# A change to a kernel

A Trainium2 kernel in raw Bass. Each change is traced through the code before it is run; then its result is given, and at the end why.

## The inputs

From the reference program:

~~~python
D_MODEL = 1024
BATCH = 1
SEQ = 256
DEPTH = 2
CHUNK = 64
EPS = 1e-6
CONV_CH = D_MODEL // 2
CONV_WIDTH = 31
GLA_HEADS = 4
GLA_DK = D_MODEL // 16
GLA_DV = D_MODEL // 8
GLA_GATE_RANK = 16
GLA_GATE_TAU = 16.0
FOX_HEADS = 16
FOX_HD = D_MODEL // FOX_HEADS
Q_BLOCK = 128
PEER_HEADS = 8
PEER_NKEYS = 128
PEER_N = PEER_NKEYS * PEER_NKEYS
PEER_QDIM = 256
PEER_TOPK = 16
PEER_TOKEN_BLOCK = 128
EVEN_IN = 2 * CONV_CH + 2 * GLA_HEADS * GLA_DK + 2 * GLA_HEADS * GLA_DV + GLA_GATE_RANK
ODD_IN = 3 * FOX_HEADS * FOX_HD + FOX_HEADS
DEPTH_2 = 1
N_Q_HEADS = 8
N_KV_HEADS = 2
HEAD_DIM = 64
Q_GROUP = N_Q_HEADS // N_KV_HEADS
ATT_WIDTH = N_Q_HEADS * HEAD_DIM
KV_WIDTH = N_KV_HEADS * HEAD_DIM
WINDOW = 128
ATT_BLOCK = 128
SGU_WIDTH = D_MODEL // 2
SGU_GROUPS = 8
SGU_GROUP_DIM = SGU_WIDTH // SGU_GROUPS
SGU_CHUNK = 128
N_BRANCHES = 2
IN_WIDTH = ATT_WIDTH + 2 * KV_WIDTH + 2 * SGU_WIDTH + N_BRANCHES * D_MODEL
D_FF = 256 * ((8 * D_MODEL // 3 + 255) // 256)
def setup_inputs(seed=0):
    out = dict(first_inputs(seed))
    for name, value in second_inputs(seed + 1).items():
        if name != "x":
            out[name + "_2"] = value
    return out
def setup_inputs(seed=0):
    import zlib
    import numpy as np
    out = dict(_drawn_inputs(seed))
    spreads = {}
    factors = {'ev_conv_ln_b': 4.533,
     'ev_gate_b': 2.918,
     'od_q_norm_g': 4.445,
     'od_k_norm_g': 4.658,
     'ffn_norm': 3.79,
     'q_norm_2': 8.0,
     'k_norm_2': 8.0,
     'sinks_2': 115.264,
     'sgu_norm_2': 5.371,
     'conv_b_2': 4.786,
     'b_s_2': 3.157,
     'ffn_norm_2': 2.836}
    for name, (base, spread) in spreads.items():
        noise = np.random.default_rng([zlib.crc32(name.encode()), seed]).standard_normal(out[name].shape)
        drawn = base * np.exp(spread * noise) if base else spread * noise
        out[name] = jnp.asarray(drawn.astype(out[name].dtype))
    for name, factor in factors.items():
        out[name] = (out[name] * factor).astype(out[name].dtype)
    return out
~~~

## The kernel

This version passes the check below. Parts that the changes do not touch are left out, as marked.

~~~python
from contextlib import ExitStack
import numpy as np
import concourse.bass as bass
from concourse import mybir
F32 = mybir.dt.float32
F32R = mybir.dt.float32r
BF16 = mybir.dt.bfloat16
F16 = mybir.dt.float16
I32 = mybir.dt.int32
U16 = mybir.dt.uint16
U32 = mybir.dt.uint32
ALU = mybir.AluOpType
ACT = mybir.ActivationFunctionType
AX = mybir.AxisListType
P = 128
T = 256
TB = T // P
D = 1024
KC = D // P
# ... lines 20 to 22 left out
RING = 3
BODY = 6
GROUP_T = 8
QUAD = 4
UNITS = 3
PIECE = 1024
# ... lines 29 to 31 left out
CC = CONV_CH // P
GH, DK, DV, CHUNK, RANK, TAU = 4, 64, 128, 64, 16, 16.0
NCH = T // CHUNK
LEVELS = [32, 16, 8, 4, 2, 1]
# ... lines 36 to 44 left out
G_EV, G_PEER0, G_OD, G_PEER1, G_MIX2, G_FFN2 = range(6)
NORMS = 6
def build(nc, a, out):
    ctx = ExitStack()
    with ctx:
# ... lines 50 to 53 left out
        bank = [ctx.enter_context(nc.psum_tensor(f"bank{i}", [P, 512], F32)) for i in range(8)]
        big = sb("big", [P, 128 * T])
        ring = sb("ring", [P, RING, PIECE])
# ... lines 57 to 61 left out
        one = sb("one", [P, 1])
        ones = one[:, :].to_broadcast([P, P])
# ... lines 64 to 66 left out
        gains = sb("gains", [P, NORMS * KC])
# ... lines 68 to 79 left out
        by_token = big[:, 24576:24576 + TB * D]
# ... lines 81 to 92 left out
        def carve(n, size=1):
            at = cursor[0]
            cursor[0] += n
            assert cursor[0] <= 27904, cursor
            return big[:, at:at + n]
        rt, rr = (big[:, 27904 + i * T:27904 + (i + 1) * T] for i in range(2))
        rr_and_tokens, rr_tokens = big[:, 27904 + T:27904 + 2 * T + TB], big[:, 27904 + 2 * T:27904 + 2 * T + TB]
        sq = big[:, 28672:28672 + KC * T]
# ... lines 101 to 104 left out
        xv, sqv = b3(xT[:, :], KC), b3(sq, KC)
# ... lines 106 to 111 stand in the diff
        cw, cb, lng, lnb = ev_small[:, 0:o], ev_small[:, o:o + 4], ev_small[:, o + 4:o + 8], ev_small[:, o + 8:o + 12]
# ... lines 113 to 120 left out
        e_q, e_k, e_r = carve(2 * T), carve(2 * T), carve(4 * T)
        e_v = carve(TB * GH * DV)
        e_glr = carve(T)
        at_zb = cursor[0]
# ... lines 125 to 132 stand in the diff
        e_o, e_osq, e_orr = carve(4 * T), carve(4 * T), carve(4 * T)
        e_y = carve(KC * T)
        e_mask = carve(7 * P).bitcast(I32)
        e_si, e_ti, e_xr = carve(P).bitcast(I32), carve(P).bitcast(I32), carve(2 * P).bitcast(I32)
# ... lines 137 to 182 left out
        f_half = [sco[:, j * T:(j + 1) * T] for j in range(BODY)]
# ... lines 184 to 190 stand in the diff
            key_scored scores_out gate_shifted gate_exped slots_ready slots_turned turned
            quadrupled matched first_hot second_hot gates_spread gated pool_step dve_step act_step
            ev_z_ready ev_z_in ev_z_log ev_o_log ln_log ev_decay_part ev_fade
            ev_expb ev_expk ev_dif ev_difexp ev_qk_level ev_level ev_level_in ev_kdec ev_kdec_turned ev_kdt
            ev_gate ev_r ev_chunk_sums ev_states ev_o ev_o_out ev_o_sq ev_o_sum ev_o_root ev_y
            conv_input conv_step taps_laid conv_mixed ln_sum ln_centred ln_sq ln_var ln_root ln_normed ev_ya
# ... lines 197 to 200 left out
            sgu_mixed sgu_y merged_out merged ff_half ff_in ff_last ff_silu ff_z ff_gated ff_tap""".split()
# ... lines 202 to 210 stand in the diff
                ("od_in_c", "od_in", 11, POOL), ("od_out", "od_out", 8, POOL),
                ("wq1", "wq1", 16, POOL), ("u1", "u1", HALF, POOL), ("u1b", "u1", HALF, DVE),
                ("v1", "v1", HALF, DVE), ("v1b", "v1", HALF, DVE),
# ... lines 214 to 228 stand in the diff
        of_u = [starts[f"u{layer}"] for layer in range(2)]
# ... lines 230 to 242 left out
        def _(sp):
# ... lines 244 to 276 left out
                    load(piece(at + j), k0 + j)
# ... lines 278 to 284 stand in the diff
                    sp.dma_start(o_fb[:, 0:1], a["od_fb"]).then_inc(g["od_tables_loaded"], 16)
                    sp.dma_start(keysb, a["keys1"]).then_inc(g["keys_loaded"], 16)
                if name == "sb_in":
                    sp.wait_ge(g["x_ready"], 4 * 4)
                    sp.dma_start(s_ws, a["sb_ws"]).then_inc(g["sb_tables_loaded"], 16)
                    sp.dma_start(s_bs, a["sb_bs"]).then_inc(g["sb_tables_loaded"], 16)
                    sp.dma_start(s_norm, a["sb_norm"]).then_inc(g["sb_tables_loaded"], 16)
                    sp.dma_start(f_cw, a["ff_cw"]).then_inc(g["sb_tables_loaded"], 16)
                    sp.dma_start(f_cb, a["ff_cb"]).then_inc(g["sb_tables_loaded"], 16)
            for j in range(4):
                sp.wait_ge(g["x_ready"], 4 * 5 + j + 1)
                sp.dma_start(out[:, j * 512:(j + 1) * 512], xT[:, j * 512:(j + 1) * 512]).then_inc(g["stored"], 16)
            sp.wait_ge(g["stored"], 64)
        @block.gpsimd
        def _(pool):
            steps = [0]
            def step(ins):
                steps[0] += 1
                ins.then_inc(g["pool_step"], 1)
            def settle():
                pool.wait_ge(g["pool_step"], steps[0])
# ... lines 306 to 318 left out
            step(pool.memset(b3(e_reset, NCH)[:, :, 0:1], 0.0))
# ... lines 320 to 326 stand in the diff
                count, t0 = 2 * (T // GROUP_T) * layer + m, i * (3 * GROUP_T) + (m % (T // GROUP_T)) * GROUP_T
# ... lines 328 to 330 left out
                for rows, at, n in ((e_rows, 0, 2), (g_parts[:, :], 2, PARTS)):
                    for r in range(n):
                        v = rows[:, r * T:(r + 1) * T][:, bass.ds(t0, GROUP_T)].rearrange("p (t o) -> p t o", o=1)
                        last = pool.tensor_copy(dst[:, at + r], v.to_broadcast([P, GROUP_T, QUAD]))
                last.then_inc(g["quadrupled"], 1)
            def lows(name, first, end):
                k0 = starts[name] + first
                loops = (end - first) // BODY
# ... lines 339 to 355 stand in the diff
                lows(f"u{layer}", 0, HALF)
# ... lines 357 to 380 left out
                else:
# ... lines 382 to 395 left out
                    pool.wait_ge(g["sb_tables_loaded"], 16 * 5)
# ... lines 397 to 402 left out
                    lows("sb_ab", 0, 8)
                    lows("sb_out", 0, 8)
                    lows("up", 0, 4)
        @block.scalar
        def _(act):
            n, u = [0], [0]
            nh = [0]
# ... lines 410 to 421 stand in the diff
                    act.wait_ge(g["pieces_used"], n[0])
                for j in range(4):
                    ready(j)
                    A(xh[:, 2 * j:2 * j + 2, :], b3(src[:, j * 512:(j + 1) * 512], 2), ACT.Copy).then_inc(g["x_hi_done"], 1)
            def raw_norm(k, each, units):
                def square(j):
                    act.wait_ge(g["x_ready"], 4 * (k - 1) + j + 1)
                    A(sq[:, j * 512:(j + 1) * 512], xT[:, j * 512:(j + 1) * 512], ACT.Square).then_inc(g["norm_squared"], 1)
# ... lines 430 to 516 left out
            def lay_taps(count):
                for w in range(laid[0], min(laid[0] + count, CONV_W)):
                    A(tap_diag[w], ident[:, :], ACT.Copy, scale=cw[:, w * CC + CC - 1:w * CC + CC]).then_inc(g["taps_laid"], 1)
                laid[0] += count
            nc.scalar.preload_act_table_set(LN_EXP)
            highs(1)
            act.wait_ge(g["gains_loaded"], 16)
            for j in range(4):
                act.wait_ge(x_quarter[j], 16)
                for c in (2 * j, 2 * j + 1):
                    last = A(xh[:, c, :], xv[:, c, :], ACT.Copy, scale=gains[:, G_EV * KC + c:G_EV * KC + c + 1])
                last.then_inc(g["ev_raw_hi"], 1)
# ... lines 529 to 571 stand in the diff
                act.wait_ge(g["units_out"], 7 + j)
                for b in range(TB):
# ... lines 574 to 584 stand in the diff
            for r in range(2):
                act.wait_ge(g["ev_o"], r + 1)
# ... lines 587 to 593 stand in the diff
            A(e_r, e_r, ACT.Silu).then_inc(g["ev_r"], 1)
            nc.scalar.preload_act_table_set(LN_EXP)
            highs(24)
            def y_high(j):
                A(xh[:, 2 * j:2 * j + 2, :], b3(e_y[:, j * 512:(j + 1) * 512], 2), ACT.Copy).then_inc(g["x_hi_done"], 1)
            act.wait_ge(g["pieces_used"], 21)
# ... lines 600 to 602 left out
            highs(25)
            act.wait_ge(g["ln_centred"], 4)
            A(e_sq2, e_xc, ACT.Square).then_inc(g["ln_sq"], 1)
            highs(26)
            act.wait_ge(g["ln_var"], 1)
            roots([(e_mu[:, 0:T], bank[7][:, 0:T])], CONV_CH, "ln_log", "ln_root", 0)
            nc.scalar.preload_act_table(ACT.Silu)
            act.wait_ge(g["ln_normed"], 1)
            for c in range(CC):
                A(e_y[:, (4 + c) * T:(5 + c) * T], e_xn[:, c * T:(c + 1) * T], ACT.Silu, bias=lnb[:, c:c + 1],
                  scale=lng[:, c:c + 1]).then_inc(g["ev_ya"], 1)
# ... lines 614 to 618 left out
            highs(n[0] + 2)
            def experts(layer):
                raw_norm(1 + 2 * layer, True, 8)
                for s in range(8):
                    act.wait_ge(g["key_scored"], 8 * layer + s + 1)
                    A(sco[:, s * 512:(s + 1) * 512], bank[4 + s % 4][:, :], ACT.Copy).then_inc(g["scores_out"], 1)
# ... lines 625 to 800 left out
            def last_tap(m, i=0):
# ... lines 802 to 806 left out
                for half in range(2):
                    col = m * 2 + half
                    last = A(f_zc[m % 3][:, half * T:(half + 1) * T], b3(f_z[m % 3], 2)[:, half, 2:ZW], ACT.Identity,
                             scale=f_cw[:, bass.ds(i * 18 + (3 * col + 2), 1)], bias=f_cb[:, bass.ds(i * 6 + col, 1)])
# ... lines 811 to 864 left out
        def _(dve):
# ... lines 866 to 868 left out
            def step(ins):
                steps[0] += 1
                ins.then_inc(g["dve_step"], 1)
            def settle():
                dve.wait_ge(g["dve_step"], steps[0])
            xs, ax = [0], [0]
            def low_pair(src, j):
                dve.wait_ge(g["x_hi_done"], 4 * xs[0] + j + 1)
                c = slice(2 * j, 2 * j + 2)
                V.tensor_tensor(xl[:, c, :], b3(src, KC)[:, c, :], xh[:, c, :].bitcast(F32), ALU.subtract).then_inc(g["x_lo_done"], 1)
            def lows_of(src):
                for j in range(4):
# ... lines 881 to 887 stand in the diff
                dve.wait_ge(g["ax_hi"], i * BODY + (ax[0] + k + 1))
                c = (k0 + k) % RING
                V.tensor_tensor(xl[:, c, :], src(k, i), xh[:, c, :].bitcast(F32), ALU.subtract).then_inc(g["ax_lo"], 1)
            def accumulated(name, count, src):
                k0 = starts[name]
                for k in range(RING):
                    low(k0 + k)
# ... lines 895 to 905 left out
            def raw_norm(k, each, work):
                def add(j):
                    dve.wait_ge(g["norm_squared"], 4 * k + j + 1)
                    settle()
                    ins = V.tensor_tensor(sq[:, 0:512], sq[:, 0:512], sq[:, j * 512:(j + 1) * 512], ALU.add)
# ... lines 911 to 914 left out
                def raw_low(j):
                    dve.wait_ge(g["raw_hi"], 4 * (k - 1) + j + 1)
                    for c in (2 * j, 2 * j + 1):
                        last = V.scalar_tensor_tensor(xl[:, c, :], xv[:, c, :], gains[:, k * KC + c:k * KC + c + 1],
                                                      xh[:, c, :].bitcast(F32), ALU.mult, ALU.subtract)
                    last.then_inc(g["raw_lo"], 1)
# ... lines 921 to 949 left out
            def residual(pieces, each):
# ... lines 951 to 954 left out
                for j in range(4):
# ... lines 956 to 960 left out
                    V.tensor_tensor(v, bank[j if not each else 4 + j][:, :], v, ALU.add).then_inc(g["x_ready"], 1)
                acc[0] += not each
            def blocks(first, end):
                for lv in range(first, end):
                    sh = LEVELS[lv].bit_length() - 1
                    step(V.tensor_scalar(e_xr[:, P:2 * P], e_xr[:, 0:P], sh, None, ALU.arith_shift_right))
                    step(V.tensor_scalar(e_mask[:, 6 * P:7 * P], e_ti, sh, 1, ALU.arith_shift_right, ALU.bitwise_and))
                    settle()
                    step(V.tensor_scalar(e_mask[:, lv * P:(lv + 1) * P], e_xr[:, P:2 * P], 1.0, None, ALU.is_equal))
                    settle()
                    step(V.tensor_tensor(e_mask[:, lv * P:(lv + 1) * P], e_mask[:, lv * P:(lv + 1) * P],
                                         e_mask[:, 6 * P:7 * P], ALU.bitwise_and))
                    settle()
            def scaled(dst, unit, pieces):
# ... lines 975 to 1004 stand in the diff
                V.tensor_scalar(e_zb[:, f * T:(f + 1) * T], bank[5][:, f * T:(f + 1) * T], gb[:, f:f + 1], None,
# ... lines 1006 to 1014 stand in the diff
            settle()
            for f in range(2):
# ... lines 1017 to 1031 stand in the diff
                dve.wait_ge(g["units_out"], 4 if half else 2)
                pair = slice(2 * half, 2 * half + 2)
                V.tensor_tensor(uv[:, pair, CONV_W - 1:UW], b3(e_val, CC)[:, pair], b3(e_sig, CC)[:, pair],
                                ALU.mult).then_inc(g["conv_input"], 1)
                dve.wait_ge(g["conv_input"], half + 1)
            stepped, at_step = [0], [0] * CC
            def tap(c, w):
                if w:
                    dve.wait_ge(g["conv_step"], at_step[c])
                    ins = V.scalar_tensor_tensor(cv[:, c, :], uv[:, c, w:w + T], cw[:, w * CC + c:w * CC + c + 1], cv[:, c, :],
                                                 ALU.mult, ALU.add)
                else:
                    ins = V.tensor_scalar(cv[:, c, :], uv[:, c, 0:T], cw[:, c:c + 1], cb[:, c:c + 1], ALU.mult, ALU.add)
# ... lines 1045 to 1047 left out
            def first_taps(first, end):
                for w in range(first, end):
                    tap(0, w)
                    tap(1, w)
            def three_taps(first, end):
                for j in range(first, end):
                    tap(0, 15 + j)
                    tap(2, 2 * j)
                    tap(1, 15 + j)
                    if j < 15:
                        tap(2, 2 * j + 1)
            atv = e_at.rearrange("p (r c t) -> p r c t", r=2, t=P)
            def take(at, lv):
                if at:
                    dve.wait_ge(g["ev_level_in"], 2 * at)
                else:
                    dve.wait_ge(g["ev_blank"], 1)
                    settle()
                for r in range(2):
                    dve.wait_ge(g["ev_level"], at + 1)
# ... lines 1068 to 1116 stand in the diff
            settle()
            for c, src in ((1, bank[6][:, 0:256]), (2, bank[7][:, 256:512])):
                for f in range(2):
                    e = f * T + c * CHUNK + CHUNK - 1
                    step(V.scalar_tensor_tensor(st[:, c, f], st[:, c - 1, f], e_eb[:, e:e + 1], src[:, f * DV:(f + 1) * DV],
# ... lines 1122 to 1128 stand in the diff
            dve.wait_ge(g["ev_o_root"], 2)
# ... lines 1130 to 1133 left out
            for f in range(2):
                dst = e_y[:, 2 * f * T:2 * (f + 1) * T].rearrange("p (r t) -> p r t", r=2)
                gate = e_r[:, 2 * f * T:2 * (f + 1) * T].rearrange("p (r t) -> p r t", r=2)
# ... lines 1137 to 1146 stand in the diff
                            e_mu[:, 0:T].rearrange("p (o t) -> p o t", o=1).to_broadcast([P, CC, T]),
# ... lines 1148 to 1153 stand in the diff
            dve.wait_ge(g["pieces_used"], n[0])
            for j in range(4):
                v = xT[:, j * 512:(j + 1) * 512]
                V.tensor_tensor(v, bank[OUT_BANKS[j]][:, :], v, ALU.add).then_inc(g["x_ready"], 1)
            def add_halves(layer, p, i=0):
                dve.wait_ge(g["copied"], i * BODY + (NK * layer + p + 1))
                V.tensor_tensor(big[:, bass.ds(i * BODY * T + p * T, T)], expert_bank(p)[:, 0:T],
                                half_at(p), ALU.add).then_inc(g["summed"], 1)
# ... lines 1162 to 1495 left out
            def convolve(m, i=0):
# ... lines 1497 to 1500 left out
                for tap in range(2):
                    if tap:
                        dve.wait_ge(g["ff_tap"], i * 2 * UNITS + (2 * m + 2))
                    for half in range(2):
                        ins = V.scalar_tensor_tensor(zc[:, half, :], z[:, half, tap:tap + T],
# ... lines 1506 to 1560 left out
        def _(pe):
# ... lines 1562 to 1566 left out
            def raw_units(k, each, units):
# ... lines 1568 to 1587 left out
                for s in range(units):
# ... lines 1589 to 1594 left out
                    for j in range(2):
# ... lines 1596 to 1598 left out
                        else:
                            last = features(dst, w, (wait("raw_hi"), wait("raw_lo")) if s == j == 0 else None)
                        last.then_inc(g["pieces_used"], 1)
# ... lines 1602 to 1606 left out
            def weights(at, i):
                k = n[0] + at
                pe.wait_ge(*low_bits(k, i))
# ... lines 1610 to 1616 stand in the diff
                xs[0] += 1
# ... lines 1618 to 1620 left out
            def features(dst, w, ready=None):
# ... lines 1622 to 1652 left out
            def token_unit():
                if u[0] >= UNITS:
                    pe.wait_ge(g["units_out"], u[0] - UNITS + 1)
                for j in range(2):
                    hi, lo, low_ready = weights_in_turn(j, 0)
                    for b in range(TB):
                        dst, t = unit_bank(u[0])[:, b * T:(b + 1) * T], slice(b * P, (b + 1) * P)
                        for c in range(4):
                            cols = slice(c * T, (c + 1) * T)
                            first = j == 0 and b == 0 and c == 0
                            mm(dst, xh[:, 4 * j + c, t], hi[:, cols], start=first, stop=False, skip_group_check=True)
                            mm(dst, xl[:, 4 * j + c, t], hi[:, cols], start=False, stop=False, skip_group_check=True)
                    low_ready()
                    for b in range(TB):
                        dst, t = unit_bank(u[0])[:, b * T:(b + 1) * T], slice(b * P, (b + 1) * P)
                        for c in range(4):
                            cols = slice(c * T, (c + 1) * T)
                            last = mm(dst, xh[:, 4 * j + c, t], lo[:, cols], start=False, stop=False, skip_group_check=True)
                    last.then_inc(g["pieces_used"], 1)
                n[0] += 2
                u[0] += 1
            def unit(make, pieces=2, at=0, q=0, i=0, ready=None):
                if u[0] + q >= UNITS:
                    pe.wait_ge(g["units_out"], i * UNITS + (u[0] + q - UNITS + 1))
                for j in range(pieces):
                    w = weights_in_turn(at + j, i)
                    make(unit_bank(u[0] + q)[:, j * T:(j + 1) * T], w, ready if j == 0 else None).then_inc(g["pieces_used"], 1)
            def one_unit(make, pieces=2, ready=None):
                unit(make, pieces, ready=ready)
                n[0] += pieces
                u[0] += 1
            def unit_loop(units):
                loops = units // UNITS
                if loops:
                    with pe.Fori(0, loops) as i:
                        for q in range(UNITS):
                            unit(features, 2, 2 * q, q, i)
                n[0] += BODY * loops
                u[0] += UNITS * loops
# ... lines 1692 to 1698 stand in the diff
                    return mm(dst[:, 0:T], lo[:, rows[c]], xh[:, c, :], start=False, stop=False, skip_group_check=True)
                if ready:
                    pe.wait_ge(*low_bits(k, i))
                    for c in range(KC):
                        ready[0](c)
                        mm(dst[:, 0:T], hi[:, rows[c]], xh[:, c, :], start=(c == 0), stop=False, skip_group_check=True)
# ... lines 1705 to 1742 left out
            def clear_banks():
                any_finite = ident[:, :].bitcast(BF16)
                for j in range(4):
                    for half in range(2):
                        mm(bank[4 + j][:, half * T:(half + 1) * T], zeros[:, :], any_finite, start=(half == 0), stop=False,
                           skip_group_check=True)
# ... lines 1749 to 1788 left out
            def first_piece():
                hi, lo, low_ready = weights_in_turn(0, 0)
                dst = unit_bank(0)[:, 0:T]
                for c in range(KC):
                    if c % 2 == 0:
                        pe.wait_ge(g["ev_raw_hi"], c // 2 + 1)
                    mm(dst, hi[:, c * P:(c + 1) * P], xh[:, c, :], start=(c == 0), stop=False)
                for c in range(KC):
                    if c % 2 == 0:
                        pe.wait_ge(g["ev_raw_lo"], c // 2 + 1)
# ... lines 1799 to 1802 left out
                last.then_inc(g["pieces_used"], 1)
# ... lines 1804 to 1816 stand in the diff
            pe.wait_ge(g["units_out"], 1)
            for f in range(2):
                last = mm(bank[5][:, f * T:(f + 1) * T], w_gate2[0:RANK, f * P:(f + 1) * P], e_glr[0:RANK, :], start=True, stop=True)
            last.then_inc(g["ev_z_ready"], 1)
# ... lines 1821 to 1827 stand in the diff
                if at >= 2:
                    pe.wait_ge(g["ev_level_in"], 2 * (at - 1))
                for f in range(2):
                    for b in range(TB):
                        for r in range(2):
                            rows = slice(64 * r, 64 * r + 64)
                            cols = slice(f * T + b * P, f * T + b * P + P)
                            last = mm(bank[4 + 2 * (at % 2) + r][:, (f * TB + b) * P:(f * TB + b + 1) * P],
                                      ke[rows, cols], qe[rows, cols], start=True, stop=True)
                last.then_inc(g["ev_level"], 1)
            def last_chunk_taps(first, end):
                pe.wait_ge(g["conv_input"], 2)
                pe.wait_ge(g["taps_laid"], end)
                for w in range(first, end):
                    at = (CC - 1) * UW + w
# ... lines 1843 to 1860 stand in the diff
# ... lines 1861 to 1867 left out
            pe.wait_ge(g["units_out"], 9)
# ... lines 1869 to 1880 left out
            for r in range(2):
                rows = slice(64 * r, 64 * r + 64)
                for f in range(2):
                    h = 2 * f + r
                    for b in range(TB):
                        dst = bank[6 + r][:, (f * TB + b) * P:(f * TB + b + 1) * P]
                        last = mm(dst, e_v[:, b * 512 + h * DV:b * 512 + (h + 1) * DV], atv[:, r, f, b, :], start=True, stop=False)
                        for c in (2 * b, 2 * b + 1):
                            if c:
# ... lines 1890 to 1896 stand in the diff
            last.then_inc(g["ev_o_sum"], 1)
            last_chunk_taps(22, CONV_W)
            pe.wait_ge(g["units_out"], 11)
            ready = next_split()
            for j in range(8):
# ... lines 1902 to 1905 left out
                for k in range(4):
# ... lines 1907 to 1909 left out
                    for m in range(2):
                        cols = slice(m * 512 + k * P, m * 512 + (k + 1) * P)
                        mm(dst[:, m * T:(m + 1) * T], hi[:, cols], xh[:, chunk, :], start=(half == 0 and k == m == 0), stop=False,
                           skip_group_check=True)
# ... lines 1914 to 2243 left out
~~~

## The check

Each version is built for the chip and then run in the instruction-level simulator with its race detector on. The run must end, and the outputs must be finite and agree with the reference within bounds. A version can fail by a data race, a semaphore race, a deadlock, NaN or inf, wrong values, a read of memory that it has not written, or a refusal by the build. The simulator fills memory that was never written with NaN and refuses most reads of bytes that still belong to an earlier tile.

## Change 1, to the kernel above

~~~diff
--- before.py
+++ after.py
@@ -106,6 +106,7 @@
         x_both = b3(x_parts[:, :], KC)
         xh, xl = x_both[:, :, 0:T], x_both[:, :, T:2 * T]
         h32 = sq
+        xg, xgv = sq, sqv
         cursor[0] = 0
         ev_small = carve(4 * CONV_W + 4 * 3 + 2 + 2)
         o = 4 * CONV_W
@@ -125,8 +126,6 @@
         e_zb, e_az, e_mn, e_ln, e_la, e_b, e_eb, e_kd, e_qb = (carve(2 * T) for _ in range(9))
         e_reset = carve(T)
         e_dif = [carve(2 * T) for _ in LEVELS]
-        e_qe = [carve(2 * T) for _ in range(2)]
-        e_ke = [carve(2 * T) for _ in range(2)]
         e_at = carve(2 * 2 * TB * P)
         e_kdt = carve(TB * 2 * P)
         e_state = carve(3 * 2 * DV)
@@ -184,7 +183,7 @@
         f_bank = [(2, 3), (0, 1), (5, 6)]
         assert f_at + FC * T <= 27904
         rows_dram = nc.dram_tensor("rows_dram", (FH, T), F32).ap()
-        names = """gains_loaded ev_raw_hi ev_raw_lo ev_squares ev_blank ev_tables_loaded tables_loaded keys_loaded od_tables_loaded sb_tables_loaded stored
+        names = """gains_loaded ev_raw_hi ev_raw_lo ev_whole ev_blank ev_tables_loaded tables_loaded keys_loaded od_tables_loaded sb_tables_loaded stored
             consts
             pieces_used units_out copied summed w_hi_done lo_pool lo_dve x_hi_done x_lo_done x_freed ax_hi ax_lo
             norm_squared raw_hi raw_lo raw_used squares_added norm_summed norm_log norm_root bank_done by_token_act by_token_dve turned_back h_ready x_ready
@@ -202,9 +201,9 @@
         g = {n: sem(n) for n in names}
         slot_loaded = [sem(f"slot_loaded{i}") for i in range(RING)]
         x_quarter = [sem(f"x_quarter{i}") for i in range(4)]
-        POOL, DVE = range(2)
+        POOL, DVE, WHOLE = range(3)
         HALF = NK // 2
-        RUNS = [("ev_in", "ev_in", 21, POOL), ("ev_out", "ev_out", 8, POOL),
+        RUNS = [("ev_in", "ev_in", 13, DVE), ("ev_in_b", "ev_in", 8, WHOLE), ("ev_out", "ev_out", 8, DVE),
                 ("wq0", "wq0", 16, POOL), ("u0", "u0", HALF, POOL), ("u0b", "u0", HALF, DVE),
                 ("v0", "v0", HALF, DVE), ("v0b", "v0", HALF, DVE),
                 ("od_in", "od_in", 2, POOL), ("od_in_b", "od_in", 12, DVE),
@@ -214,15 +213,19 @@
                 ("sb_in", "sb_in", 3, POOL), ("sb_in_b", "sb_in", 4, DVE),
                 ("sb_in_c", "sb_in", 24, POOL), ("sb_ab", "sb_ab", 8, POOL), ("sb_out", "sb_out", 8, POOL),
                 ("up", "up", 4, (POOL, DVE)), ("up_b", "up", 2 * FC - 4, DVE), ("down", "down", FC, DVE)]
-        starts, by_dve = {}, []
+        starts, maker = {}, []
         for name, _, count, who in RUNS:
-            starts[name] = len(by_dve)
-            by_dve += [(who[j % 2] if isinstance(who, tuple) else who) == DVE for j in range(count)]
-        total_pieces = len(by_dve)
+            starts[name] = len(maker)
+            maker += [who[j % 2] if isinstance(who, tuple) else who for j in range(count)]
+        total_pieces = len(maker)
+        def highs_up_to(k):
+            return k + 1 - maker[:k + 1].count(WHOLE)
         def low_bits(k, i=0):
-            so_far = by_dve[:k + 1].count(by_dve[k])
-            in_body = by_dve[k + 1:k + 1 + BODY].count(by_dve[k])
-            return g["lo_dve" if by_dve[k] else "lo_pool"], i * in_body + so_far
+            if maker[k] == WHOLE:
+                return g["pieces_used"], k + 1
+            so_far = maker[:k + 1].count(maker[k])
+            in_body = maker[k + 1:k + 1 + BODY].count(maker[k])
+            return g["lo_dve" if maker[k] == DVE else "lo_pool"], i * in_body + so_far
         def unit_bank(u):
             return bank[u % UNITS]
         TURNED = 60
@@ -278,7 +281,7 @@
             loaded = set()
             for name, array, count, _ in RUNS:
                 stream(name, array, count)
-                if name == "ev_in":
+                if name == "ev_in_b":
                     sp.dma_start(keysb, a["keys0"]).then_inc(g["keys_loaded"], 16)
                 if name == "od_in":
                     sp.wait_ge(g["x_ready"], 4 * 2)
@@ -320,7 +323,7 @@
             settle()
             pool.memset(eps[:, :], EPS).then_inc(g["consts"], 1)
             def low(k, i=0, w=0):
-                pool.wait_ge(g["w_hi_done"], i * BODY + (k + 1))
+                pool.wait_ge(g["w_hi_done"], i * BODY + highs_up_to(k))
                 pool.tensor_tensor(w_lo[:, k % RING, :], ring[:, k % RING, :], w_hi[:, k % RING, :].bitcast(F32),
                                    ALU.subtract).then_inc(g["lo_pool"], 1)
             def quadruple(layer, m, i=0):
@@ -339,17 +342,14 @@
                 if loops > 1:
                     with pool.Fori(0, loops) as i:
                         for j in range(BODY):
-                            if not by_dve[k0 + j]:
+                            if maker[k0 + j] == POOL:
                                 low(k0 + j, i)
                 else:
                     loops = 0
                 for j in range(BODY * loops, end - first):
-                    if not by_dve[k0 + j]:
+                    if maker[k0 + j] == POOL:
                         low(k0 + j)
-            lows("ev_in", 0, 3)
             pool.memset(e_at, 0.0).then_inc(g["ev_blank"], 1)
-            lows("ev_in", 3, 21)
-            lows("ev_out", 0, 8)
             for layer in range(2):
                 lows(f"wq{layer}", 0, 16)
                 pool.wait_ge(g["x_lo_done"], (8, 20)[layer])
@@ -410,12 +410,16 @@
             A = nc.scalar.activation
             def high(k, i=0):
                 act.wait_ge(slot_loaded[k % RING], i * (16 * BODY // RING) + 16 * (k // RING + 1))
-                if k >= RING:
-                    act.wait_ge(g["pieces_used"], i * BODY + (k - RING + 1))
+                last = k - RING
+                while last >= 0 and maker[last] == WHOLE:
+                    last -= RING
+                if last >= 0:
+                    act.wait_ge(g["pieces_used"], i * BODY + (last + 1))
                 A(w_hi[:, k % RING, :], ring[:, k % RING, :], ACT.Copy).then_inc(g["w_hi_done"], 1)
             def highs(to):
                 while nh[0] < min(to, total_pieces):
-                    high(nh[0])
+                    if maker[nh[0]] != WHOLE:
+                        high(nh[0])
                     nh[0] += 1
             def split(src, ready):
                 if n[0]:
@@ -529,43 +533,43 @@
             highs(2)
             for j in range(4):
                 A(sq[:, j * 512:(j + 1) * 512], xT[:, j * 512:(j + 1) * 512], ACT.Square).then_inc(g["norm_squared"], 1)
-            highs(3)
+            highs(6)
             act.wait_ge(g["consts"], 1)
             act.wait_ge(g["norm_summed"], 1)
             roots([(rr_and_tokens, bank[4][:, 0:T + TB])], D, "norm_log", "norm_root", G_EV)
-            highs(6)
+            highs(8)
             act.wait_ge(g["ev_z_in"], 2)
             A(e_az, e_zb, ACT.Abs).then_inc(g["act_step"], 1)
             act.wait_ge(g["act_step"], 1)
             A(e_az, e_az, ACT.Exp, scale=-1.0).then_inc(g["act_step"], 1)
             act.wait_ge(g["act_step"], 2)
             A(e_ln, e_az, ACT.Ln, bias=1.0).then_inc(g["ev_z_log"], 1)
-            highs(8)
+            highs(9)
             def gate(half):
                 act.wait_ge(g["units_out"], 3 + 2 * half)
                 v = e_sig[:, half * 512:(half + 1) * 512]
                 A(v, v, ACT.Sigmoid).then_inc(g["ev_gate"], 1)
             gate(0)
             nc.scalar.preload_act_table_set(LN_EXP)
-            highs(9)
+            highs(10)
             act.wait_ge(g["ev_decay_part"], 2)
             A(e_eb, e_b, ACT.Exp).then_inc(g["ev_expb"], 1)
-            act.wait_ge(g["ev_tables_loaded"], 32)
             for lv in range(len(LEVELS)):
                 act.wait_ge(g["ev_dif"], 2 * lv + 2)
                 A(e_dif[lv], e_dif[lv], ACT.Exp).then_inc(g["ev_difexp"], 1)
                 if lv == 2:
-                    highs(10)
+                    highs(11)
             act.wait_ge(g["ev_fade"], 1)
             A(e_kd, e_kd, ACT.Exp).then_inc(g["ev_expk"], 1)
             nc.scalar.preload_act_table(ACT.Sigmoid)
-            highs(11)
-            lay_taps(6)
             highs(12)
+            for j in range(4):
+                for c in (2 * j, 2 * j + 1):
+                    last = A(xgv[:, c, :], xv[:, c, :], ACT.Copy, scale=gains[:, G_EV * KC + c:G_EV * KC + c + 1])
+            last.then_inc(g["ev_whole"], 1)
+            highs(13)
             gate(1)
-            for k in range(13, 17):
-                lay_taps(6)
-                highs(k)
+            act.wait_ge(g["ev_tables_loaded"], 32)
             lay_taps(CONV_W)
             def v_unit(j):
                 act.wait_ge(g["pieces_used"], 15 + 2 * j)
@@ -574,11 +578,8 @@
                     last = A(token_major(e_v, 512, j)[:, b], unit_bank(7 + j)[:, b * T:(b + 1) * T], ACT.Copy,
                              scale=rr_tokens[:, b:b + 1])
                 last.then_inc(g["units_out"], 1)
-            highs(17)
             v_unit(0)
-            highs(19)
             v_unit(1)
-            highs(21)
             nc.scalar.preload_act_table_set(LN_EXP)
             act.wait_ge(g["ev_kdec_turned"], 1)
             A(e_kdt, bank[6][:, :], ACT.Copy).then_inc(g["ev_kdt"], 1)
@@ -587,7 +588,7 @@
                 A(e_o[:, r * 512:(r + 1) * 512], bank[6 + r][:, :], ACT.Copy).then_inc(g["ev_o_out"], 1)
             act.wait_ge(g["ev_o_out"], 2)
             A(e_osq, e_o, ACT.Square).then_inc(g["ev_o_sq"], 1)
-            highs(23)
+            highs(24)
             act.wait_ge(g["ev_o_sum"], 1)
             roots([(e_orr[:, r * 512:(r + 1) * 512], bank[4 + r][:, :]) for r in range(2)], DV, "ev_o_log", "ev_o_root", 0)
             act.wait_ge(g["units_out"], 11)
@@ -881,7 +882,7 @@
                     low_pair(src, j)
                 xs[0] += 1
             def low(k, i=0):
-                dve.wait_ge(g["w_hi_done"], i * BODY + (k + 1))
+                dve.wait_ge(g["w_hi_done"], i * BODY + highs_up_to(k))
                 V.tensor_tensor(w_lo[:, k % RING, :], ring[:, k % RING, :], w_hi[:, k % RING, :].bitcast(F32),
                                 ALU.subtract).then_inc(g["lo_dve"], 1)
             def chunk(k0, k, src, i=0):
@@ -975,30 +976,35 @@
                 dve.wait_ge(g["pieces_used"], pieces)
                 V.tensor_tensor(b3(dst, 2), b3(unit_bank(unit)[:, :], 2),
                                 rr.rearrange("p (o t) -> p o t", o=1).to_broadcast([P, 2, T]), ALU.mult).then_inc(g["units_out"], 1)
-            dve.wait_ge(g["gains_loaded"], 16)
-            for j in range(4):
+            def raw_low(j):
                 dve.wait_ge(g["ev_raw_hi"], j + 1)
                 for c in (2 * j, 2 * j + 1):
                     last = V.scalar_tensor_tensor(xl[:, c, :], xv[:, c, :], gains[:, G_EV * KC + c:G_EV * KC + c + 1],
                                                   xh[:, c, :].bitcast(F32), ALU.mult, ALU.subtract)
                 last.then_inc(g["ev_raw_lo"], 1)
-            for j in range(1, 4):
-                dve.wait_ge(g["norm_squared"], j + 1)
-                settle()
-                ins = V.tensor_tensor(sq[:, 0:512], sq[:, 0:512], sq[:, j * 512:(j + 1) * 512], ALU.add)
-                if j < 3:
-                    step(ins)
-                else:
-                    ins.then_inc(g["ev_squares"], 1)
             dve.wait_ge(g["consts"], 1)
             step(V.tensor_tensor(e_xr[:, 0:P], e_si, e_ti, ALU.bitwise_xor))
             settle()
-            blocks(0, 1)
+            blocks(0, 2)
+            dve.wait_ge(g["gains_loaded"], 16)
+            raw_low(0)
+            raw_low(1)
+            low(0)
+            raw_low(2)
+            raw_low(3)
+            low(1)
+            blocks(2, 3)
+            low(2)
+            blocks(3, 4)
+            low(3)
+            blocks(4, 6)
+            step(V.tensor_scalar(e_mask[:, 6 * P:7 * P], e_xr[:, 0:P], 0.0, None, ALU.is_equal))
+            low(4)
             dve.wait_ge(g["norm_root"], 1)
             dve.wait_ge(g["pieces_used"], 1)
             V.tensor_tensor(e_glr, unit_bank(0)[:, 0:T], rr, ALU.mult).then_inc(g["units_out"], 1)
-            blocks(1, 4)
             scaled(e_val[:, 0:512], 1, 3)
+            low(5)
             dve.wait_ge(g["ev_z_ready"], 1)
             dve.wait_ge(g["ev_tables_loaded"], 32)
             for f in range(2):
@@ -1006,9 +1012,8 @@
                                 ALU.add).then_inc(g["ev_z_in"], 1)
             dve.wait_ge(g["ev_z_in"], 2)
             step(V.tensor_scalar(e_mn, e_zb, 0.0, 1.0 / TAU, ALU.min, ALU.mult))
-            blocks(4, 6)
-            step(V.tensor_scalar(e_mask[:, 6 * P:7 * P], e_xr[:, 0:P], 0.0, None, ALU.is_equal))
             scaled(e_sig[:, 0:512], 2, 5)
+            low(6)
             settle()
             dve.wait_ge(g["ev_z_log"], 1)
             step(V.scalar_tensor_tensor(e_la, e_ln, -1.0 / TAU, e_mn, ALU.mult, ALU.add))
@@ -1017,15 +1022,25 @@
                 V.tensor_tensor_scan(e_b[:, f * T:(f + 1) * T], e_reset, e_la[:, f * T:(f + 1) * T], 0.0,
                                      ALU.mult, ALU.add).then_inc(g["ev_decay_part"], 1)
             dve.wait_ge(g["ev_decay_part"], 2)
-            for lv, m in enumerate(LEVELS):
-                bm = e_b.rearrange("p (a m) -> p a m", m=2 * m)
-                dm = e_dif[lv].rearrange("p (a m) -> p a m", m=2 * m)
-                ref = bm[:, :, m - 1:m].to_broadcast([P, 2 * T // (2 * m), m])
-                V.tensor_tensor(dm[:, :, 0:m], ref, bm[:, :, 0:m], ALU.subtract).then_inc(g["ev_dif"], 1)
-                V.tensor_tensor(dm[:, :, m:2 * m], bm[:, :, m:2 * m], ref, ALU.subtract).then_inc(g["ev_dif"], 1)
+            def both_halves(lv):
+                m = LEVELS[lv]
+                return [x.rearrange("p (a m) -> p a m", m=2 * m)[:, :, half * m:(half + 1) * m]
+                        for x in (e_dif[lv], e_b, e_k, e_q) for half in range(2)]
+            def difference(lv):
+                m = LEVELS[lv]
+                lower, upper, b_lower, b_upper = both_halves(lv)[:4]
+                ref = b_lower[:, :, m - 1:m].to_broadcast([P, 2 * T // (2 * m), m])
+                V.tensor_tensor(lower, ref, b_lower, ALU.subtract).then_inc(g["ev_dif"], 1)
+                V.tensor_tensor(upper, b_upper, ref, ALU.subtract).then_inc(g["ev_dif"], 1)
+            for lv in range(3):
+                difference(lv)
+            low(7)
+            for lv in range(3, 6):
+                difference(lv)
             b8 = b3(e_b, 2 * NCH)
             V.tensor_tensor(b3(e_kd, 2 * NCH), b8[:, :, CHUNK - 1:CHUNK].to_broadcast([P, 2 * NCH, CHUNK]), b8,
                             ALU.subtract).then_inc(g["ev_fade"], 1)
+            low(8)
             cv, uv = b3(e_conv, CC), e_u.rearrange("p (c t) -> p c t", c=CC)
             def conv_input(half):
                 dve.wait_ge(g["ev_gate"], half + 1)
@@ -1068,49 +1083,55 @@
                     V.copy_predicated(atv[:, r], e_mask[:, lv * P:(lv + 1) * P].rearrange("p (o t) -> p o t", o=1).to_broadcast([P, 4, P]),
                                       b3(bank[4 + 2 * (at % 2) + r][:, :], 4)).then_inc(g["ev_level_in"], 1)
             def faded(lv):
+                lower, upper = both_halves(lv)[:2]
+                k_lower, q_upper = both_halves(lv)[4], both_halves(lv)[7]
                 dve.wait_ge(g["ev_difexp"], lv + 1)
-                if lv >= 2:
-                    dve.wait_ge(g["ev_level"], lv)
-                V.tensor_tensor(e_qe[lv % 2], e_q, e_dif[lv], ALU.mult).then_inc(g["ev_qk_level"], 1)
-                V.tensor_tensor(e_ke[lv % 2], e_k, e_dif[lv], ALU.mult).then_inc(g["ev_qk_level"], 1)
+                V.tensor_tensor(lower, lower, k_lower, ALU.mult).then_inc(g["ev_qk_level"], 1)
+                V.tensor_tensor(upper, upper, q_upper, ALU.mult).then_inc(g["ev_qk_level"], 1)
             conv_input(0)
-            first_taps(0, 4)
             scaled(e_val[:, 512:1024], 3, 7)
-            first_taps(4, 9)
+            first_taps(0, 2)
+            low(9)
+            first_taps(2, 5)
             scaled(e_sig[:, 512:1024], 4, 9)
-            first_taps(9, 15)
-            conv_input(1)
-            three_taps(0, 1)
+            low(10)
+            first_taps(5, 8)
+            low(11)
+            first_taps(8, 10)
             dve.wait_ge(g["pieces_used"], 11)
             V.scalar_tensor_tensor(b3(e_q, 2), b3(unit_bank(5)[:, :], 2), DK ** -0.5,
                                    rr.rearrange("p (o t) -> p o t", o=1).to_broadcast([P, 2, T]),
                                    ALU.mult, ALU.mult).then_inc(g["units_out"], 1)
-            three_taps(1, 3)
+            low(12)
+            first_taps(10, 15)
+            conv_input(1)
+            three_taps(0, 1)
             scaled(e_k, 6, 13)
             dve.wait_ge(g["units_out"], 7)
             faded(0)
             faded(1)
+            faded(2)
+            three_taps(1, 2)
             dve.wait_ge(g["ev_expk"], 1)
             V.tensor_tensor(e_kd, e_k, e_kd, ALU.mult).then_inc(g["ev_kdec"], 1)
             dve.wait_ge(g["ev_expb"], 1)
             V.tensor_tensor(e_qb, e_q, e_eb, ALU.mult).then_inc(g["ev_kdec"], 1)
             take(0, 6)
             take(1, 0)
-            faded(2)
-            three_taps(3, 5)
+            faded(3)
+            three_taps(2, 4)
             take(2, 1)
-            faded(3)
             take(3, 2)
             faded(4)
-            three_taps(5, 7)
+            faded(5)
+            three_taps(4, 6)
             take(4, 3)
-            faded(5)
             take(5, 4)
-            three_taps(7, 9)
+            three_taps(6, 8)
             dve.wait_ge(g["units_out"], 9)
             scaled(e_r[:, 0:512], 9, 19)
             take(6, 5)
-            three_taps(9, 11)
+            three_taps(8, 9)
             dve.wait_ge(g["ev_chunk_sums"], 1)
             st = e_state.rearrange("p (c f n) -> p c f n", c=3, f=2)
             step(V.tensor_copy(st[:, 0], bank[7][:, 0:256].rearrange("p (f n) -> p f n", f=2)))
@@ -1122,7 +1143,10 @@
                                                 ALU.mult, ALU.add))
                 settle()
             V.memset(neg_row[:, 0:1], 0.0).then_inc(g["ev_states"], 1)
-            three_taps(11, 16)
+            three_taps(9, 16)
+            low(21)
+            low(22)
+            low(23)
             scaled(e_r[:, 512:1024], 10, 21)
             dve.wait_ge(g["conv_mixed"], 1)
             V.tensor_scalar(cv[:, CC - 1, :], bank[3][:, T:2 * T], cb[:, CC - 1:CC], None, ALU.add).then_inc(g["conv_step"], 1)
@@ -1137,10 +1161,13 @@
                 V.tensor_tensor(dst, e_o.rearrange("p (r f t) -> p f r t", r=2, f=2)[:, f], gate, ALU.mult).then_inc(g["ev_y"], 1)
             low_pair(e_y, 0)
             low_pair(e_y, 1)
+            low(24)
             dve.wait_ge(g["ln_sum"], 1)
             for c in range(CC):
                 V.scalar_tensor_tensor(b3(e_xc, CC)[:, c, :], bank[6][:, 0:T], -1.0 / CONV_CH, cv[:, c, :],
                                        ALU.mult, ALU.add).then_inc(g["ln_centred"], 1)
+            low(25)
+            low(26)
             dve.wait_ge(g["ln_centred"], 4)
             dve.wait_ge(g["ln_root"], 1)
             V.tensor_tensor(b3(e_xn, CC), b3(e_xc, CC),
@@ -1148,6 +1175,8 @@
                             ALU.mult).then_inc(g["ln_normed"], 1)
             low_pair(e_y, 2)
             low_pair(e_y, 3)
+            low(27)
+            low(28)
             xs[0] += 1
             u[0] = 11
             n[0] = 29
@@ -1610,7 +1639,7 @@
                 return w_hi[:, k % RING, :], w_lo[:, k % RING, :]
             def weights_in_turn(at, i):
                 k = n[0] + at
-                pe.wait_ge(g["w_hi_done"], i * BODY + (k + 1))
+                pe.wait_ge(g["w_hi_done"], i * BODY + highs_up_to(k))
                 return w_hi[:, k % RING, :], w_lo[:, k % RING, :], lambda: pe.wait_ge(*low_bits(k, i))
             def next_split():
                 base = 4 * xs[0]
@@ -1692,7 +1721,7 @@
                 for q in range(units % UNITS):
                     one_unit(features)
             def wide(dst, k, i=0, ready=None, freeing=False):
-                pe.wait_ge(g["w_hi_done"], i * BODY + (k + 1))
+                pe.wait_ge(g["w_hi_done"], i * BODY + highs_up_to(k))
                 hi, lo = w_hi[:, k % RING, :], w_lo[:, k % RING, :]
                 rows = [slice(c * P, (c + 1) * P) for c in range(KC)]
                 def low_weights(c):
@@ -1804,13 +1833,15 @@
                 n[0] += 1
                 u[0] += 1
             first_piece()
+            one_unit(features)
             pe.wait_ge(g["consts"], 1)
-            pe.wait_ge(g["ev_squares"], 1)
-            for c in range(2):
-                mm(bank[4][:, 0:T], ones, sqv[:, c, :], start=(c == 0), stop=(c == 1))
+            for c in range(KC):
+                if c % 2 == 0:
+                    pe.wait_ge(g["norm_squared"], c // 2 + 1)
+                mm(bank[4][:, 0:T], ones, sqv[:, c, :], start=(c == 0), stop=(c == KC - 1))
             for b in range(TB):
-                for c in range(2):
-                    last = mm(bank[4][:, T + b:T + b + 1], sqv[:, c, b * P:(b + 1) * P], one[:, :], start=(c == 0), stop=(c == 1))
+                for c in range(KC):
+                    last = mm(bank[4][:, T + b:T + b + 1], sqv[:, c, b * P:(b + 1) * P], one[:, :], start=(c == 0), stop=(c == KC - 1))
             last.then_inc(g["norm_summed"], 1)
             one_unit(features)
             pe.wait_ge(g["ev_tables_loaded"], 32)
@@ -1821,7 +1852,7 @@
             def level(at, lv):
                 if lv < 6:
                     pe.wait_ge(g["ev_qk_level"], 2 * (lv + 1))
-                    qe, ke = e_qe[lv % 2], e_ke[lv % 2]
+                    qe, ke = e_dif[lv], e_dif[lv]
                 else:
                     pe.wait_ge(g["units_out"], 7)
                     qe, ke = e_q, e_k
@@ -1843,18 +1874,37 @@
                     last = mm(bank[3][:, T:2 * T], tap_diag[w], e_u[:, at:at + T], start=(w == 0), stop=(w == CONV_W - 1))
                 if end == CONV_W:
                     last.then_inc(g["conv_mixed"], 1)
-            for _ in range(5):
+            def whole_unit(by_token):
+                pe.wait_ge(g["units_out"], u[0] - UNITS + 1)
+                pe.wait_ge(g["ev_whole"], 1)
+                for j in range(2):
+                    k = n[0]
+                    pe.wait_ge(slot_loaded[k % RING], 16 * (k // RING + 1))
+                    w = ring[:, k % RING, :]
+                    if by_token:
+                        for b in range(TB):
+                            for c in range(4):
+                                last = mm(unit_bank(u[0])[:, b * T:(b + 1) * T], xgv[:, 4 * j + c, b * P:(b + 1) * P],
+                                          w[:, c * T:(c + 1) * T], start=(j == b == c == 0), stop=False, skip_group_check=True)
+                    else:
+                        for c in range(KC):
+                            last = mm(unit_bank(u[0])[:, j * T:(j + 1) * T], w[:, c * P:(c + 1) * P], xgv[:, c, :],
+                                      start=(c == 0), stop=(c == KC - 1))
+                    last.then_inc(g["pieces_used"], 1)
+                    n[0] += 1
+                u[0] += 1
+            for _ in range(4):
                 one_unit(features)
-            token_unit()
+            whole_unit(True)
             level(0, 6)
             level(1, 0)
-            token_unit()
+            whole_unit(True)
             level(2, 1)
             level(3, 2)
             last_chunk_taps(0, 8)
             level(4, 3)
             level(5, 4)
-            one_unit(features)
+            whole_unit(False)
             level(6, 5)
             pe.wait_ge(g["ev_kdec"], 2)
             pe.wait_ge(g["ev_level_in"], 12)
@@ -1890,7 +1940,7 @@
                                 last = mm(dst[:, (c % 2) * CHUNK:(c % 2 + 1) * CHUNK], st[rows, c - 1, f, :],
                                           e_qb[rows, f * T + c * CHUNK:f * T + (c + 1) * CHUNK], start=False, stop=(c % 2 == 1))
                 last.then_inc(g["ev_o"], 1)
-            one_unit(features)
+            whole_unit(False)
             pe.wait_ge(g["ev_o_sq"], 1)
             for r in range(2):
                 last = mm(bank[4 + r][:, :], ones, e_osq[:, r * 512:(r + 1) * 512], start=True, stop=True)
~~~

### Trace

1. The diff, in order.
- Names: `xg, xgv = sq, sqv`; `e_qe` and `e_ke` removed; `ev_squares` becomes `ev_whole`.
- RUNS: ev_in pieces 0..12 DVE, ev_in_b 13..20 WHOLE, ev_out 21..28 DVE. `maker`, `highs_up_to` and `low_bits` are rewritten.
- SP: the keys load follows `ev_in_b`.
- Pool: the ev lows are gone and `low` waits on `highs_up_to(k)`.
- ACT: `high` skips back over WHOLE pieces, the `highs(...)` calls are renumbered, xg is written, and the taps are laid in one go.
- DVE: the square adds are removed, `low(0..12)` and `low(21..28)` are inserted, and the level products go in place into `e_dif`.
- PE: the norm sums eight chunks, `whole_unit` replaces two token and two feature units, and levels read `e_dif`.

2. Does xg over `sq` collide with the norm? ACT squares into `sq`, and PE reads it for bank 4 and increments `norm_summed`. ACT passes `act.wait_ge(g["norm_summed"], 1)` well before the xg copies. The range 28672..30720 lies above rr and its token columns (28160..28418). PE waits `ev_whole` before reading xg. Where `tap_diag` lies is left out, so nothing is concluded about it.

3. Norm sums on bank 4: eight matmuls start at c == 0 and stop at c == 7, then the two columns T and T+1 each start their own group. The Trainium skill's PSUM page says `first_mm` clears bits over the bank and leaves data alone, so the finished columns 0..255 survive. The waits on `norm_squared` 1..4 cover the chunk pairs, which replaces the removed `ev_squares`.

4. Are the level products still right? `both_halves` lists dif, b, k, q, each lower then upper, so index 4 is the lower k and index 7 the upper q. Lower positions hold k·exp(ref−b) and upper ones q·exp(b−ref). The mask keeps only pairs whose XOR shifted equals 1 and whose query bit is set, so lower keys meet upper queries. `ev_qk_level` still rises by 2 a level, and six separate `e_dif` buffers make the removed `ev_level` wait unnecessary.

5. Whole units: u=7 (pieces 13, 14) on bank 1 waits `units_out` 5; u=8 on bank 2 waits 6; u=9 on bank 0 waits 7; u=10 on bank 1 waits 8. The token form starts only at j=b=c=0; its other half finds clear bits and overwrites. ring and xg are both F32. `v_unit` waits `units_out` 7+j, which keeps ACT's increments behind DVE's seven.

6. Counts. `w_hi_done` holds 13 after piece 12, and piece 21 makes 14 = `highs_up_to(21)` = 22−8. `high(21)` walks 18, 15, 12 and waits `pieces_used` 13; `high(22)` walks back to 10 and waits 11; `high(23)` to 11 and waits 12. All pieces 0..12 and 21..28 have one `low` each on DVE. The loader's wait is left out; `low_bits` for WHOLE gives `pieces_used` k+1, usable for slot reuse.

7. Early progress. `high(3)` needs `pieces_used` 1, that is, `low(0)` and all four raw_lows, which precede `low(3)` on DVE. `high(5)` needs 3: pieces 1 and 2, which PE does before the norm. After the norm, `high(7)` needs piece 4, with `low(4)` already issued. `high(8)` needs piece 5 and `low(5)`, both before the DVE waits on ACT's logs. `high(10)` needs piece 7 and `low(7)`, placed after difference(2). `high(12)` needs piece 9 and `low(9)`, placed before `low(12)`. No cycle here.

8. Middle. DVE's `low(21..23)` come after `ev_states`. ACT reaches `highs(24)` after `ev_o`, which needs `ev_states`; `high(23)` needs load 23 and hence probably `pieces_used` 21, from the whole unit that PE runs before `ev_o_sq`. This moves.

9. Late part: do the new lows on DVE match the highs on ACT, whose lines here are unchanged? ACT runs `highs(25)`, `act.wait_ge(g["ln_centred"], 4)`, the Square, `highs(26)`, `act.wait_ge(g["ln_var"], 1)`, roots, then `act.wait_ge(g["ln_normed"], 1)`, the Silu loop, and only later `highs(n[0] + 2)`. Since `highs(to)` runs while `nh[0] < to`, `highs(26)` ends with `high(25)`.

At that point `w_hi_done` is 13 (pieces 0..12) + 5 (21..25) = 18.

DVE runs `low(24)`, `ln_sum`, the four `ln_centred` writes, `low(25)`, `low(26)`, then waits `ln_root` and writes `ln_normed`. `low(26)` waits `w_hi_done` ≥ `highs_up_to(26)` = 27−8 = 19.

10. Can the nineteenth increment arrive otherwise? Only `high` increments `w_hi_done` in the printed code, and it is ACT's. `high(26)` comes after ACT's wait on `ln_normed`. That increment stands on DVE's queue after `low(26)`. DVE waits for 19; ACT waits for `ln_normed`. Each waits on the other.

Lines 600 to 602 are left out, but the unchanged `highs(25)` and `highs(26)` after them would be empty if those lines ran further ahead. In the version before, these low parts belonged to Pool, so the late `high(26)` held up no DVE instruction that ACT needed.

11. Remaining places: `low(27)` and `low(28)` follow `ln_normed` and the last `low_pair`s, so they do not join this cycle. Tap ranges 0..2..5..8..10..15 and three_taps 0,1,2,4,6,8,9,16 cover everything once. `blocks` settles after each level, so mask slot 6 is free before its final write.

12. Weighing: the earlier queues advance, and the arithmetic and in-place products look sound. The cycle at `low(26)` against `ln_normed` holds on every schedule, since both queues are in order. The forecast is a deadlock near the end of the first mixer's layer norm; the unseen lines 600 to 602 and `roots` are the only residual doubt.

Verdict before the run: it deadlocks (chance of passing: 6 in 100).

### Result

The version deadlocked.

~~~text
DeadlockException: Deadlock detected!
simulate(): machine quiescent with 48 timeline(s) still parked — deadlock:
  core 0 I-113: parked on SemWait { wait: SyncWait { sync_type: semaphore, id: 118, ant_name: Some("lo_dve"), wait_mode: sem_ge_imm, wait_value: Some(19), wait_reg: None }, receive_overhead_ns: 0 }
  core 0 I-1291: parked on SemWait { wait: SyncWait { sync_type: semaphore, id: 116, ant_name: Some("w_hi_done"), wait_mode: sem_ge_reg, wait_value: None, wait_reg: Some("Pool_tmp_1288") }, receive_overhead_ns: 35 }
  core 0 I-2309: parked on SemWait { wait: SyncWait { sync_type: semaphore, id: 190, ant_name: Some("ln_normed"), wait_mode: sem_ge_imm, wait_value: Some(1), wait_reg: None }, receive_overhead_ns: 8 }
  core 0 I-4901: parked on SemWait { wait: SyncWait { sync_type: semaphore, id: 116, ant_name: Some("w_hi_done"), wait_mode: sem_ge_imm, wait_value: Some(19), wait_reg: None }, receive_overhead_ns: 7 }
[cut]
~~~

## Trying a fix

Steps 9 and 10 found this fault. ACT is parked on `ln_normed` at 1, and DVE's `low(26)` on `w_hi_done` at 19. `low(26)` must follow `ln_normed`; after `low_pair(e_y, 3)` it also delays no half that PE needs. The message is cut.

~~~diff
--- before.py
+++ after.py
@@ -1168,5 +1168,4 @@
                                        ALU.mult, ALU.add).then_inc(g["ln_centred"], 1)
             low(25)
-            low(26)
             dve.wait_ge(g["ln_centred"], 4)
             dve.wait_ge(g["ln_root"], 1)
@@ -1176,4 +1175,5 @@
             low_pair(e_y, 2)
             low_pair(e_y, 3)
+            low(26)
             low(27)
             low(28)
~~~

DVE can write `ln_normed` with `w_hi_done` at 18, so ACT goes on to `high(26)`. The later `low(26)`, `low(27)` and `low(28)` keep their order, so every `lo_dve` count stands. `high(28)` needs piece 25, whose low part and input halves come earlier on DVE. The left-out lines 614 to 618 likely set ACT's `n[0]` to 29. A race or wrong value hidden behind the deadlock is the main risk; passing is likely. Chance of passing: 85 in 100.

The patched version passed the check.

The run confirms that moving `low(26)` removes the deadlock; the patched version was not run on a chip. The patch cures the fault and gives up only the place of `low(26)` ahead of the `ln_root` wait. "`low(26)` must follow `ln_normed`" is too strong: `highs(27)` before ACT's `ln_normed` wait could likely serve, unproven. The forecast guessed at lines 614 to 618, and its "input halves" rest on left-out PE lines.

## Why change 1 failed

The deciding rule is that a wait holds back everything behind it on its own queue. It comes from the code's waits and from the Trainium skill's PSUM page, which says that the ScalarE and VectorE queues are strict FIFO. Before the change Pool made these low parts, so no such wait stood ahead of `ln_normed` on DVE. A chip would hang too.

The trace in hindsight. Steps 9 and 10 decided it, and the recount agrees with their numbers. Step 8's "hence probably `pieces_used` 21" rested on the unprinted loader, and step 10 left lines 600 to 602 open; the parked waits settle that the unseen lines did not run the highs further ahead. The patched version passes, so no second fault was hidden behind the deadlock, as far as the check shows.

To carry over. When work that waits on another engine's count moves to a new engine's queue, compare each wait value with the increments that the producer issues before its first wait that needs an instruction behind the moved wait. The producer's other waits do no harm if they can be met without that queue's later work. Here `highs(to)` stops at piece `to` − 1, so `low(26)` needed `highs(27)` ahead of ACT's wait, or a place after the `ln_normed` write.
